# A change to a kernel

A Trainium2 kernel in Tile for eight cores. Each change is traced through the code before it is run; then its result is given, and at the end why.

## The inputs

From the reference program:

~~~python
D_MODEL = 1024
BATCH = 1
SEQ = 512
DEPTH = 1
CHUNK = 64
N_META = 16
QBLK = 128
SB_HEADS = 8
SB_HEAD_DIM = D_MODEL // SB_HEADS
DF_HEADS = 8
DF_HEAD_DIM = D_MODEL // (2 * DF_HEADS)
SB_W = SB_HEADS * SB_HEAD_DIM
DF_QK_W = DF_HEADS * 2 * DF_HEAD_DIM
DF_V_W = DF_HEADS * 2 * DF_HEAD_DIM
IN_W = 3 * SB_W + 2 * DF_QK_W + DF_V_W
D_FF = -(-(8 * D_MODEL) // (3 * 256)) * 256
EPS = 1e-6
kernel_name = 'hybrid_stickbreak_diffattn_block'
_drawn_inputs = setup_float32
def setup_float32(seed: int = 0) -> dict:
    key = jax.random.key(0)
    ks = jax.random.split(key, 20)
    f32 = jnp.float32
    nrm = lambda k, shape, scale: (jax.random.normal(k, shape, f32) * scale)
    gain = lambda k, shape: 1.0 + 0.05 * jax.random.normal(k, shape, f32)
    return {
        'x': jax.random.normal(ks[0], (BATCH, SEQ, D_MODEL), f32),
        'meta': nrm(ks[1], (N_META, D_MODEL), 1.0),
        'norm_mix_g': gain(ks[2], (DEPTH, D_MODEL)),
        'w_in': nrm(ks[3], (DEPTH, D_MODEL, IN_W), D_MODEL ** -0.5),
        'w_gate': nrm(ks[4], (DEPTH, D_MODEL, 2 * D_MODEL), D_MODEL ** -0.5),
        'b_gate': nrm(ks[5], (DEPTH, 2 * D_MODEL), 0.1),
        'lam_q1': nrm(ks[6], (DEPTH, DF_HEAD_DIM), 0.1),
        'lam_k1': nrm(ks[7], (DEPTH, DF_HEAD_DIM), 0.1),
        'lam_q2': nrm(ks[8], (DEPTH, DF_HEAD_DIM), 0.1),
        'lam_k2': nrm(ks[9], (DEPTH, DF_HEAD_DIM), 0.1),
        'subln_g': gain(ks[10], (DEPTH, 2 * DF_HEAD_DIM)),
        'w_br_sb': nrm(ks[11], (DEPTH, SB_W, D_MODEL), SB_W ** -0.5),
        'w_br_df': nrm(ks[12], (DEPTH, DF_V_W, D_MODEL), DF_V_W ** -0.5),
        'w_out': nrm(ks[13], (DEPTH, D_MODEL, D_MODEL), D_MODEL ** -0.5),
        'norm_ffn_g': gain(ks[14], (DEPTH, D_MODEL)),
        'w_ffn_gate': nrm(ks[15], (DEPTH, D_MODEL, D_FF), D_MODEL ** -0.5),
        'w_ffn_up': nrm(ks[16], (DEPTH, D_MODEL, D_FF), D_MODEL ** -0.5),
        'w_ffn_down': nrm(ks[17], (DEPTH, D_FF, D_MODEL), D_FF ** -0.5),
        'norm_final_g': gain(ks[18], (D_MODEL,)),
    }
def setup_float32(seed=0):
    import zlib
    import numpy as np
    out = dict(_drawn_inputs(seed))
    spreads = {}
    factors = {'lam_q1': 172.336, 'lam_k2': 200.0, 'lam_k1': 8.0}
    for name, (base, spread) in spreads.items():
        noise = np.random.default_rng([zlib.crc32(name.encode()), seed]).standard_normal(out[name].shape)
        drawn = base * np.exp(spread * noise) if base else spread * noise
        out[name] = __import__('jax').numpy.asarray(drawn.astype(out[name].dtype))
    for name, factor in factors.items():
        out[name] = (out[name] * factor).astype(out[name].dtype)
    return out
def setup_inputs():
    return {k: jnp.asarray(v).astype(jnp.bfloat16) for k, v in setup_float32(0).items()}
~~~

## The kernel

This version passes the check below.

~~~python
from contextlib import ExitStack
import concourse.bass as bass
from concourse import mybir
from concourse.masks import make_identity
BF = mybir.dt.bfloat16
F32 = mybir.dt.float32
AF = mybir.ActivationFunctionType
ALU = mybir.AluOpType
AX = mybir.AxisListType
ENG = mybir.EngineType
ALL = ("core_a", "core_b", "hbm")
NEG = -1.0e30
EPS = 1e-6
LNEXP = "natural_log_exp_and_others"
def input_shard_spec():
    return {
        "w_gate": (None, None, ALL),
        "b_gate": (None, ALL),
        "w_ffn_gate": (None, None, ALL),
        "w_ffn_up": (None, None, ALL),
        "w_ffn_down": (None, ALL, None),
    }
def kernel(tc, ins, outs):
    nc = tc.nc
    V, S, G, T, Y = nc.vector, nc.scalar, nc.gpsimd, nc.tensor, nc.sync
    pid = nc.partition_id()
    x, meta = ins["x"], ins["meta"]
    HB = [(0, 128), (128, 128), (256, 96)]
    with (
        tc.sbuf_pool(name="const", bufs=1) as cp,
        tc.sbuf_pool(name="work", bufs=2) as wp,
        tc.psum_pool(name="ps", bufs=4) as pp,
    ):
        def bank(shape=(128, 512), dt=F32):
            return pp.tile(list(shape), dt, name="bank", tag="bank")
        def bankb(shape=(128, 512), dt=F32):
            return pp.tile(list(shape), dt, name="bankb", tag="bankb")
        r_gate = cp.tile([128, 2, 8, 64], BF, name="r_gate")
        r_sb = cp.tile([128, 8, 64], BF, name="r_sb")
        r_df = cp.tile([128, 8, 64], BF, name="r_df")
        r_hn = [cp.tile([128, 8, 2, 64], BF, name=f"r_hn{h}") for h in range(4)]
        r_rs = cp.tile([128, 8, 64], F32, name="r_rs")
        r_dn = [cp.tile([128, 2, 512], BF, name=f"r_dn{i}") for i in range(4)]
        r_y = cp.tile([128, 2, 8, 256], BF, name="r_y")
        xt = [cp.tile([128, 1024], BF, name=f"xt{i}") for i in range(5)]
        vecs = cp.tile([32, 128], BF, name="vecs")
        V.memset(vecs[:], 0.0)
        wv = cp.tile([128, 8, 256], BF, name="wv", tag="u1")
        wgt = cp.tile([128, 8, 256], BF, name="wgt", tag="u2")
        w_in = {n: cp.tile([128, 8, 128], BF, name=f"w_{n}") for n in ("qs", "ks", "qd", "kd")}
        lamv = cp.tile([128, 4, 64], BF, name="lamv")
        def load_in(dst, s):
            Y.dma_start(out=dst, in_=ins["w_in"][0, :, bass.ds(pid * 128 + s * 1024, 128)].rearrange("(k p) c -> p k c", p=128))
        def load_full(name, tagged=None):
            t = cp.tile([128, 8, 1024], BF, name=f"w_{name}")
            for q in range(4):
                Y.dma_start(out=t[:, 2 * q:2 * q + 2, :],
                            in_=ins[name][0, 256 * q:256 * q + 256, :].rearrange("(k p) c -> p k c", p=128))
            return t
        with tc.manual_schedule(engines={ENG.SP}):
            Y.dma_start(out=xt[0][16:128, :], in_=x[0, 0:112, :])
            Y.dma_start(out=xt[0][0:16, :], in_=meta[:, :])
            Y.dma_start(out=vecs[0:8, :], in_=ins["norm_mix_g"][0].rearrange("(k p) -> k p", p=128))
            Y.dma_start(out=xt[1][:], in_=x[0, 112:240, :])
            Y.dma_start(out=xt[2][:], in_=x[0, 240:368, :])
            Y.dma_start(out=xt[3][:], in_=x[0, 368:496, :])
            Y.dma_start(out=xt[4][0:16, :], in_=x[0, 496:512, :])
            load_in(w_in["ks"][:], 1)
            load_in(w_in["qs"][:], 0)
            load_in(w_in["qd"][:], 3)
            load_in(w_in["kd"][:], 4)
            load_in(wv[:, :, 0:128], 2)
            load_in(wv[:, :, 128:256], 5)
            Y.dma_start(out=vecs[8:16, :], in_=ins["norm_ffn_g"][0].rearrange("(k p) -> k p", p=128))
            Y.dma_start(out=vecs[16:18, :], in_=ins["b_gate"][0].rearrange("(k p) -> k p", p=128))
            Y.dma_start(out=vecs[18:19, :], in_=ins["subln_g"][:, :])
            for i, n in enumerate(("lam_q1", "lam_k1", "lam_q2", "lam_k2")):
                Y.dma_start(out=lamv[:, i, :], in_=ins[n][0:1, :].to_broadcast([128, 64]))
            Y.dma_start(out=wgt[:], in_=ins["w_gate"][0].rearrange("(k p) c -> p k c", p=128))
            xo = cp.tile([64, 1024], BF, name="xo")
            Y.dma_start(out=xo[:], in_=x[0, bass.ds(pid * 64, 64), :])
            gfin = cp.tile([64, 256], BF, name="gfin")
            Y.dma_start(out=gfin[:], in_=ins["norm_final_g"].rearrange("(g f) -> g f", g=4).unsqueeze(0).to_broadcast([16, 4, 256]))
            wbs = load_full("w_br_sb")
            wbd = load_full("w_br_df")
            wo = load_full("w_out")
        idb = cp.tile([128, 128], BF, name="idb")
        make_identity(nc, idb[:])
        onesf = cp.tile([128, 128], F32, name="onesf")
        G.memset(onesf[:], 1.0)
        idf = cp.tile([128, 128], F32, name="idf")
        V.tensor_copy(idf[:], idb[:])
        epst = cp.tile([128, 1], F32, name="epst")
        V.memset(epst[:], EPS)
        zsel = cp.tile([128, 2, 2, 16, 4], BF, name="zsel")
        rsel = cp.tile([128, 4, 2, 32, 2], BF, name="rsel")
        hbz = cp.tile([128, 2, 4, 4, 16, 2], BF, name="hbz")
        ssf = cp.tile([64, 4], F32, name="ssf")
        junkb = cp.tile([128, 512], BF, name="junkb")
        V.memset(junkb[:], 0.0)
        ssq = cp.tile([128, 5], F32, name="ssq")
        V.memset(ssq[:], 1.0)
        nones = cp.tile([128, 128], BF, name="nones")
        G.memset(nones[:], -1.0)
        ntri = cp.tile([128, 128], BF, name="ntri")
        G.affine_select(out=ntri[:], in_=nones[:], pattern=[[-1, 128]], compare_op=ALU.is_gt,
                        fill=0.0, base=0, channel_multiplier=1)
        zer = cp.tile([128, 144], BF, name="zer")
        G.memset(zer[:], 0.0)
        cmask = cp.tile([128, 144], BF, name="cmask")
        G.affine_select(out=cmask[:], in_=zer[:], pattern=[[1, 144]], compare_op=ALU.is_gt,
                        fill=NEG, base=0, channel_multiplier=-1)
        vv = cp.tile([128, 5, 256], BF, name="vv")
        G.memset(vv[:, 4, :], 0.0)
        ks = cp.tile([128, 640], BF, name="ks")
        G.memset(ks[:, 528:640], 0.0)
        stab = cp.tile([128, 8], F32, name="stab")
        for h in range(8):
            G.memset(stab[:, h:h + 1], 2.0 ** -(h + 1))
        slope = cp.tile([128, 1], F32, name="slope")
        G.tensor_copy(slope[:], stab[:, bass.ds(pid, 1)])
        qa = [cp.tile([128, 512], BF, name=f"qa{c}") for c in range(2)]
        ka = [cp.tile([128, 528], BF, name=f"ka{c}") for c in range(2)]
        G.memset(ka[0][64:128, :], 0.0)
        G.memset(ka[0][64:65, 256:512], 256.0)
        G.memset(ka[0][64:65, 512:528], 512.0)
        G.iota(ka[0][96:97, 0:512], pattern=[[0, 2], [1, 256]], base=0, channel_multiplier=0, allow_small_or_imprecise_dtypes=True)
        G.iota(ka[0][96:97, 512:528], pattern=[[1, 16]], base=0, channel_multiplier=0, allow_small_or_imprecise_dtypes=True)
        G.tensor_copy(ka[1][64:97, :], ka[0][64:97, :])
        for c in range(2):
            G.tensor_copy(qa[c][64:97, :], slope[64:97, 0:1].to_broadcast([33, 512]))
        dist = cp.tile([128, 128], F32, name="dist")
        G.iota(dist[:], pattern=[[1, 128]], base=0, channel_multiplier=-1, allow_small_or_imprecise_dtypes=True)
        G.tensor_scalar(dist[:], dist[:], 0.0, -2.0, op0=ALU.max, op1=ALU.mult)
        corr = cp.tile([128, 128], BF, name="corr")
        G.tensor_scalar(corr[:], dist[:], slope[:, 0:1], None, op0=ALU.mult)
        G.memset(corr[0:64, 64:128], NEG)
        onesb = cp.tile([128, 128], BF, name="onesb")
        G.memset(onesb[:], 1.0)
        G.memset(hbz[:], 0.0)
        G.memset(zsel[:], 0.0)
        emod = cp.tile([128, 16], F32, name="emod")
        G.tensor_copy(emod[:], idf[:, 0:16])
        for r in range(1, 8):
            G.tensor_tensor(out=emod[:], in0=emod[:], in1=idf[:, 16 * r:16 * r + 16], op=ALU.add)
        G.memset(rsel[:], 0.0)
        for q in range(2):
            G.tensor_copy(rsel[:, :, q, :, q], idb[:].rearrange("p (i j) -> p i j", j=32))
            for h in range(2):
                G.tensor_copy(zsel[:, h, q, :, 2 * h + q], emod[:])
        quad = cp.tile([64, 16], F32, name="quad")
        idq = idf[0:64, 0:64].rearrange("p (a g) -> p g a", g=4)
        G.tensor_tensor(out=quad[:], in0=idq[:, 0, :], in1=idq[:, 1, :], op=ALU.add)
        for g in (2, 3):
            G.tensor_tensor(out=quad[:], in0=quad[:], in1=idq[:, g, :], op=ALU.add)
        pair = cp.tile([64, 16, 4], F32, name="pair")
        G.tensor_scalar(pair[:], quad[:].unsqueeze(2).to_broadcast([64, 16, 4]), 2.0 ** -10, None, op0=ALU.mult)
        def rsqrt(out, in_, n):
            S.activation(out, in_, AF.Ln, bias=epst[0:n, 0:1])
            S.activation(out, out, AF.Exp, scale=-0.5)
        with tc.collective(
            replica_groups=[list(range(8))],
            shared_outs=[t[:] for t in (r_gate, r_sb, r_df, *r_hn, r_rs, *r_dn, r_y)],
            sems=17,
        ) as cc, tc.manual_schedule(engines={ENG.PE, ENG.Activation}):
            def send(i, out, in_, **kw):
                inc = cc.remote_dma_broadcast_einops(out, in_, remote_sem=cc.sems[i], **kw)
                cc.wait_inc(cc.sems[i], inc, acquire=[out])
            S.preload_act_table_set(LNEXP)
            xg = cp.tile([128, 8, 528], BF, name="xg", tag="u3")
            rstd = cp.tile([128, 5], F32, name="rstd")
            rbc = cp.tile([128, 528], F32, name="rbc")
            vt = cp.tile([128, 32], F32, name="vt")
            gmix, gffn, bg = vt[:, 0:8], vt[:, 8:16], vt[:, 16:18]
            vtm = cp.tile([128, 8], F32, name="vtm")
            def warm(n):
                pw_ = bankb()
                for _ in range(n):
                    T.matmul(pw_[:], lhsT=junkb[:, 0:128], rhs=junkb[:], start=True, stop=True)
            warm(5)
            pv = bank((128, 32), BF)
            T.transpose(pv[:, 0:8], vecs[0:8, :], idb[0:8, 0:8])
            V.tensor_copy(vtm[:], pv[:, 0:8])
            def nrow(i):
                return 128 if i < 4 else 16
            def x_stage(i):
                n = nrow(i)
                pt = bank((128, 8, 128), BF)
                for k in range(8):
                    T.transpose(pt[:, k, 0:n], xt[i][0:n, 128 * k:128 * k + 128], idb[0:n, 0:n])
                V.tensor_tensor(out=xg[:, :, 128 * i:128 * i + n], in0=pt[:, :, 0:n],
                                in1=vtm[:].unsqueeze(2).to_broadcast([128, 8, n]), op=ALU.mult)
                junk = wp.tile([128, 1024], BF, name="junk", tag="junk")
                S.activation(junk[0:n, :], xt[i][0:n, :], AF.Square, scale=1.0 / 32, accum_out=ssq[0:n, i:i + 1])
            def v_stage(i):
                n = nrow(i)
                pvv = bank((128, 256))
                for k in range(8):
                    T.matmul(pvv[0:n, :], lhsT=xg[:, k, 128 * i:128 * i + n], rhs=wv[:, k, :],
                             start=k == 0, stop=k == 7)
                V.tensor_scalar(vv[0:n, i, :], pvv[0:n, :], rstd[0:n, i:i + 1], None, op0=ALU.mult)
            for i in range(5):
                x_stage(i)
            rsqrt(rstd[:], ssq[:], 128)
            dg = cp.tile([128, 5, 128], F32, name="dg", tag="s_dn3")
            V.tensor_tensor(out=dg[:], in0=idf[:].unsqueeze(1).to_broadcast([128, 5, 128]),
                            in1=rstd[:].unsqueeze(2).to_broadcast([128, 5, 128]), op=ALU.mult)
            def proj(w, lo_, n):
                p = bank()
                for k in range(8):
                    T.matmul(p[:, 0:n], lhsT=w[:, k, :], rhs=xg[:, k, lo_:lo_ + n], start=k == 0, stop=k == 7)
                return p
            qs = cp.tile([128, 512], BF, name="qs")
            pks = [proj(w_in["ks"], 264 * a, 264) for a in range(2)]
            pr = [bankb(), bankb()]
            for i in range(5):
                n = nrow(i)
                T.matmul(pr[i // 4][:, 128 * (i % 4):128 * (i % 4) + n], lhsT=onesf[0:n, :], rhs=dg[0:n, i, 0:n], start=True, stop=True,
                         skip_group_check=True)
            S.copy(rbc[:, 0:512], pr[0][:])
            S.copy(rbc[:, 512:528], pr[1][:, 0:16])
            S.preload_act_table_set("softplus")
            pqs = proj(w_in["qs"], 16, 512)
            for a in range(2):
                V.tensor_tensor(out=ks[:, 264 * a:264 * a + 264], in0=pks[a][:, 0:264], in1=rbc[:, 264 * a:264 * a + 264], op=ALU.mult)
            V.scalar_tensor_tensor(out=qs[:], in0=pqs[:], scalar=128.0 ** -0.5, in1=rbc[:, 16:528], op0=ALU.mult, op1=ALU.mult)
            p = proj(w_in["qd"], 16, 512)
            for c in range(2):
                V.scalar_tensor_tensor(out=qa[c][0:64, :], in0=p[64 * c:64 * c + 64, :], scalar=0.125,
                                       in1=rbc[64 * c:64 * c + 64, 16:528], op0=ALU.mult, op1=ALU.mult)
            q0 = [0, 112, 240, 368, 496]
            zt = [f()[:] for f in (bank, bankb, bankb)]
            place = [(0, 0), (1, 0), (2, 0), (2, 272), (1, 400)]
            spf = [cp.tile([128, 512], F32, name=f"spf{i}", tag=f"v{i}") for i in range(3)]
            spb = [cp.tile([128, 512], BF, name=f"spb{i}") for i in range(3)]
            la = [cp.tile([128, 512], F32, name=f"la{i}", tag=f"y{i}") for i in range(3)]
            aT = [cp.tile([128, 512], BF, name=f"aT{i}") for i in range(3)]
            width = [512, 416, 416]
            def zs(tiles, j, lo_=0):
                b, o = place[j]
                return tiles[b][:, o + lo_:o + 512 - q0[j]]
            for j in (1, 2, 3, 4, 0):
                n = 512 - q0[j]
                T.matmul(zs(zt, j), lhsT=ks[:, 128 * j:128 * j + 128], rhs=qs[:, q0[j]:512], start=j <= 2, stop=False, skip_group_check=True)
                b, o = place[j]
                m0, m = (16, 112) if j == 0 else (0, min(128, n))
                T.matmul(zt[b][:, o:o + m], lhsT=idb[:], rhs=cmask[:, m0:m0 + m], start=False, stop=True, skip_group_check=True)
            for b in (1, 2, 0):
                S.activation(spf[b][:, 0:width[b]], zt[b][:, 0:width[b]], AF.Softplus)
                V.tensor_copy(spb[b][:, 0:width[b]], spf[b][:, 0:width[b]])
            S.preload_act_table_set(LNEXP)
            for a in range(2):
                p = proj(w_in["kd"], 264 * a, 264)
                for c in range(2):
                    V.tensor_tensor(out=ka[c][0:64, 264 * a:264 * a + 264], in0=p[64 * c:64 * c + 64, 0:264],
                                    in1=rbc[64 * c:64 * c + 64, 264 * a:264 * a + 264], op=ALU.mult)
            T.transpose(pv[:], vecs[:], idb[0:32, 0:32])
            V.tensor_copy(vt[:], pv[:])
            gsub = cp.tile([128, 1], F32, name="gsub")
            V.tensor_scalar(gsub[:], vt[:, 18:19], 0.8, None, op0=ALU.mult)
            lsum = cp.tile([128, 2], F32, name="lsum")
            lj = wp.tile([128, 64], F32, name="lj")
            for c in range(2):
                V.scalar_tensor_tensor(out=lj[:], in0=lamv[:, 2 * c, :], scalar=1.0, in1=lamv[:, 2 * c + 1, :],
                                       op0=ALU.mult, op1=ALU.mult, accum_out=lsum[:, c:c + 1])
            lex = cp.tile([128, 2], F32, name="lex")
            S.activation(lex[:], lsum[:], AF.Exp)
            nlam = cp.tile([128, 1], F32, name="nlam")
            V.scalar_tensor_tensor(out=nlam[:], in0=lex[:, 1:2], scalar=-0.2, in1=lex[:, 0:1], op0=ALU.add, op1=ALU.subtract)
            s_df = cp.tile([128, 512], BF, name="s_df")
            st = [{} for _ in range(4)]
            def df_scores(i):
                n = 144 + 128 * i
                n1 = min(n, 512)
                d0 = n - 128
                dn = n1 - d0
                sc = [bankb(), bankb()]
                rem = bank((128, 2, 16)) if i == 3 else None
                for c in range(2):
                    ql = qa[c][0:97, 128 * i:128 * i + 128]
                    T.matmul(sc[c][:, 0:n1], lhsT=ql, rhs=ka[c][0:97, 0:n1], start=True, stop=False, skip_group_check=True)
                    T.matmul(sc[c][:, d0:n1], lhsT=idb[:], rhs=corr[:, 0:dn], start=False, stop=True, skip_group_check=True)
                    if i == 3:
                        T.matmul(rem[:, c, :], lhsT=ql, rhs=ka[c][0:97, 512:528], start=True, stop=False, skip_group_check=True)
                        T.matmul(rem[:, c, :], lhsT=idb[:], rhs=corr[:, dn:128], start=False, stop=True, skip_group_check=True)
                nmx = wp.tile([128, 4], F32, name="nmx", bufs=4)
                for c in range(2):
                    V.tensor_reduce(out=nmx[:, c:c + 1], in_=sc[c][:, 0:n1], axis=AX.X, op=ALU.max, negate=True)
                if i == 3:
                    V.tensor_reduce(out=nmx[:, 2:4], in_=rem[:], axis=AX.X, op=ALU.max, negate=True)
                    V.tensor_tensor(out=nmx[:, 0:2], in0=nmx[:, 0:2], in1=nmx[:, 2:4], op=ALU.min)
                st[i].update(n=n, n1=n1, sc=sc, rem=rem, nmx=nmx)
            def df_exp(i):
                s = st[i]
                n1, nmx, rem, sc = s["n1"], s["nmx"], s["rem"], s["sc"]
                pe = wp.tile([128, 2, 528], BF, name="pe", tag="pe", bufs=4)
                den = wp.tile([128, 4], F32, name="den", bufs=4)
                for c in range(2):
                    S.activation(pe[:, c, 0:n1], sc[c][:, 0:n1], AF.Exp, bias=nmx[:, c:c + 1], accum_out=den[:, c:c + 1])
                    if i == 3:
                        S.activation(pe[:, c, 512:528], rem[:, c, :], AF.Exp, bias=nmx[:, c:c + 1], accum_out=den[:, 2 + c:3 + c])
                s.update(pe=pe, den=den)
            def df_norm(i):
                den = st[i]["den"]
                if i == 3:
                    V.tensor_tensor(out=den[:, 0:2], in0=den[:, 0:2], in1=den[:, 2:4], op=ALU.add)
                rd = wp.tile([128, 2], F32, name="rd")
                V.reciprocal(rd[:], den[:, 0:2])
                V.tensor_tensor(out=rd[:, 1:2], in0=rd[:, 1:2], in1=nlam[:], op=ALU.mult)
                dgs = wp.tile([128, 2, 128], BF, name="dgs")
                for c in range(2):
                    V.tensor_scalar(dgs[:, c, :], idb[:], rd[:, c:c + 1], None, op0=ALU.mult)
                st[i].update(dgs=dgs)
            def df_trans(i):
                df_norm(i)
                s = st[i]
                pe, dgs = s["pe"], s["dgs"]
                nt = i + 2
                wT = wp.tile([128, 5, 128], BF, name="wT")
                pw = bank((128, 4, 128))
                pw2 = bank((128, 128)) if nt == 5 else None
                for t in range(nt):
                    m = 128 if t < nt - 1 else 16
                    dst = pw[0:m, t, :] if t < 4 else pw2[0:m, :]
                    for c in range(2):
                        T.matmul(dst, lhsT=pe[:, c, 128 * t:128 * t + m], rhs=dgs[:, c, :], start=c == 0, stop=c == 1)
                nf = nt - 1
                V.tensor_copy(wT[:, 0:nf, :], pw[:, 0:nf, :])
                V.tensor_copy(wT[0:16, nf, :], pw[0:16, nf, :] if nf < 4 else pw2[0:16, :])
                s.update(wT=wT, nt=nt)
            def df_out(i):
                s = st[i]
                nt, wT = s["nt"], s["wT"]
                pod = bank((128, 128))
                for t in range(nt):
                    m = 128 if t < nt - 1 else 16
                    T.matmul(pod[:], lhsT=wT[0:m, t, :], rhs=vv[0:m, t, 128:256], start=t == 0, stop=t == nt - 1)
                oss = wp.tile([128, 2], F32, name="oss")
                oj = wp.tile([128, 128], F32, name="oj")
                S.activation(oj[:], pod[:], AF.Square, scale=128.0 ** -0.5, accum_out=oss[:, 0:1])
                rsqrt(oss[:, 1:2], oss[:, 0:1], 128)
                on = wp.tile([128, 128], BF, name="on")
                S.activation(on[:], pod[:], AF.Copy, scale=oss[:, 1:2])
                s.update(on=on)
            def df_fin(i):
                pot = bank((128, 128), BF)
                T.transpose(pot[:], st[i]["on"][:], idb[:])
                V.tensor_scalar(s_df[:, 128 * i:128 * i + 128], pot[:], gsub[:, 0:1], None, op0=ALU.mult)
            v_stage(0)
            df_scores(3)
            df_exp(3)
            for j in (1, 2, 3, 4, 0):
                for j2 in range(j, 5):
                    T.matmul(zs(zt, j, q0[j2] - q0[j]), lhsT=(ntri if j2 == j else nones)[:], rhs=zs(spb, j2),
                             start=False, stop=j2 == 4, skip_group_check=True)
            for b in (1, 2, 0):
                V.tensor_tensor(out=la[b][:, 0:width[b]], in0=zt[b][:, 0:width[b]], in1=spf[b][:, 0:width[b]], op=ALU.subtract)
                S.activation(aT[b][:, 0:width[b]], la[b][:, 0:width[b]], AF.Exp)
            v_stage(1)
            df_scores(2)
            df_exp(2)
            v_stage(2)
            v_stage(3)
            v_stage(4)
            s_gate = [cp.tile([128, 8, 64], BF, name=f"s_gate{j}") for j in range(2)]
            pgt = {}
            def gate_proj(j, half):
                if half == 0:
                    pgt[j] = bank()
                for k in range(4 * half, 4 * half + 4):
                    T.matmul(pgt[j][:], lhsT=wgt[:, k, 128 * j:128 * j + 128], rhs=xg[:, k, 16:528], start=k == 0, stop=k == 7, skip_group_check=True)
            def gate_fin(j):
                gt = wp.tile([128, 512], F32, name="gt", tag="gt")
                V.tensor_tensor(out=gt[:], in0=pgt[j][:], in1=rbc[:, 16:528], op=ALU.mult)
                V.tensor_scalar(gt[:], gt[:], bg[:, j:j + 1], -80.0, op0=ALU.add, op1=ALU.max)
                S.activation(gt[:], gt[:], AF.Exp, scale=-1.0)
                S.activation(gt[:], gt[:], AF.Ln, bias=onesf[:, 0:1])
                S.activation(s_gate[j][:], gt[:].rearrange("p (s t) -> p s t", s=8), AF.Exp, scale=-1.0)
            def gate_send(j):
                send((2, 14)[j], r_gate[:, j, :, :], s_gate[j][:], rearrange="R p S t -> S p R t")
            df_scores(1)
            df_exp(1)
            gate_proj(0, 0)
            gate_proj(0, 1)
            df_trans(3)
            po = bank()
            for j in range(5):
                T.matmul(po[:, q0[j]:512], lhsT=vv[:, j, 0:128], rhs=zs(aT, j), start=j == 0, stop=j == 4, skip_group_check=True)
            s_sb = cp.tile([128, 512], BF, name="s_sb")
            V.tensor_copy(s_sb[:], po[:])
            send(0, r_sb[:], s_sb[:].rearrange("p (s t) -> p s t", s=8), rearrange="R p S t -> S p R t")
            df_scores(0)
            df_exp(0)
            df_out(3)
            df_trans(2)
            gate_fin(0)
            gate_send(0)
            with tc.issue_after(cc.last_trigger.ins):
                wfg = cp.tile([128, 8, 352], BF, name="wfg")
                G.dma_start(out=wfg[:], in_=ins["w_ffn_gate"][0].rearrange("(k p) c -> p k c", p=128))
            gate_proj(1, 0)
            df_out(2)
            df_trans(1)
            gate_proj(1, 1)
            df_fin(3)
            df_out(1)
            df_trans(0)
            df_fin(2)
            df_out(0)
            gate_fin(1)
            df_fin(1)
            def branch(py, w, r, ms):
                for m in ms:
                    for k in range(8):
                        T.matmul(py[:, m % py.shape[1], :], lhsT=w[:, k, 128 * m:128 * m + 128], rhs=r[:, k, :], start=k == 0, stop=k == 7)
            pys = bank((128, 8, 64))
            branch(pys, wbs, r_sb, range(4))
            df_fin(0)
            send(1, r_df[:], s_df[:].rearrange("p (s t) -> p s t", s=8), rearrange="R p S t -> S p R t")
            with tc.issue_after(cc.last_trigger.ins):
                wfu = cp.tile([128, 8, 352], BF, name="wfu")
                G.dma_start(out=wfu[:], in_=ins["w_ffn_up"][0].rearrange("(k p) c -> p k c", p=128))
            gate_send(1)
            branch(pys, wbs, r_sb, range(4, 8))
            dve = ExitStack()
            dve.enter_context(tc.manual_schedule(engines={ENG.DVE}))
            ph = [f((128, 2, 64)) for f in (bank, bank, bank, bankb)]
            for m in range(8):
                T.matmul(ph[m // 2][:, m % 2, :], lhsT=xo[:, 128 * m:128 * m + 128], rhs=idb[0:64, 0:64], start=m % 2 == 0, stop=False, skip_group_check=True)
            warm(3)
            mg0 = cp.tile([128, 8, 64], F32, name="mg0", tag="v0")
            V.tensor_tensor(out=mg0[:].rearrange("p (r j) t -> p r j t", j=2), in0=r_gate[:, :, 0:4, :].rearrange("p j r t -> p r j t"),
                            in1=pys[:].rearrange("p (r j) t -> p r j t", j=2), op=ALU.mult)
            mb = cp.tile([128, 8, 64], BF, name="mb")
            for h in range(2):
                hs = slice(4 * h, 4 * h + 4)
                pyd = bankb((128, 4, 64))
                branch(pyd, wbd, r_df, range(4 * h, 4 * h + 4))
                mg1 = wp.tile([128, 4, 64], F32, name="mg1")
                V.tensor_tensor(out=mg1[:].rearrange("p (r j) t -> p r j t", j=2),
                                in0=r_gate[:, :, 4 + 2 * h:6 + 2 * h, :].rearrange("p j r t -> p r j t"),
                                in1=pyd[:].rearrange("p (r j) t -> p r j t", j=2), op=ALU.mult)
                V.tensor_tensor(out=mb[:, hs, :], in0=mg0[:, hs, :], in1=mg1[:], op=ALU.add)
            def out_proj(ms, ks_):
                for m in ms:
                    for k in ks_:
                        T.matmul(ph[m // 2][:, m % 2, :], lhsT=wo[:, k, 128 * m:128 * m + 128], rhs=mb[:, k, :], start=False, stop=k == 7, skip_group_check=True)
            out_proj(range(8), range(4))
            s_hn = cp.tile([128, 8, 64], BF, name="s_hn")
            hsq = cp.tile([128, 8, 64], BF, name="hsq")
            pss = bankb((128, 64))
            for g in range(4):
                hs = slice(2 * g, 2 * g + 2)
                p = ph[g][:]
                out_proj(range(2 * g, 2 * g + 2), range(4, 8))
                V.tensor_tensor(out=s_hn[:, hs, :], in0=p, in1=gffn[:, hs].unsqueeze(2).to_broadcast([128, 2, 64]), op=ALU.mult)
                send((3, 4, 15, 16)[g], r_hn[g][:], s_hn[:, hs, :], repeat="R p k t -> S p R k t")
                S.activation(hsq[:, hs, :], p, AF.Square, scale=1.0 / 32)
            for g in range(4):
                h = g // 2
                V.tensor_copy(hbz[:, h, 2 * (g % 2):2 * (g % 2) + 2, :, :, h], ph[g][:].rearrange("p k (i a) -> p k i a", a=16))
            warm(2)
            for k in range(8):
                T.matmul(pss[:], lhsT=onesb[:], rhs=hsq[:, k, :], start=k == 0, stop=k == 7)
            hr = cp.tile([128, 64], F32, name="hr")
            rsqrt(hr[:], pss[:], 128)
            send(5, r_rs[:], hr[:], repeat="R p t -> S p R t")
            with tc.issue_after(cc.last_trigger.ins):
                wfd = cp.tile([128, 3, 1024], BF, name="wfd")
                G.dma_start(out=wfd[:, 0:2, :], in_=ins["w_ffn_down"][0, 0:256, :].rearrange("(k p) c -> p k c", p=128))
                G.dma_start(out=wfd[0:96, 2, :], in_=ins["w_ffn_down"][0, 256:352, :])
            S.preload_act_table(AF.Silu)
            prs = bank()
            for h in range(2):
                for k in range(4):
                    T.matmul(prs[:, 128 * k:128 * k + 128], lhsT=hbz[:, h, k, :, :, :].rearrange("p i a h -> p (i a h)"), rhs=idb[:],
                             start=h == 0 and k == 0, stop=h == 1, skip_group_check=True)
            res = cp.tile([128, 512], BF, name="res")
            V.tensor_copy(res[:], prs[:])
            hid = cp.tile([128, 3, 512], BF, name="hid", tag="u3")
            rs = r_rs[:].rearrange("p r t -> p (r t)")
            acc = []
            for b in range(3):
                f = bankb if b < 2 else bank
                acc.append((f()[:], f()[:]))
            def ffn(b, g):
                o, m = HB[b]
                for w, t in zip((wfg, wfu), acc[b]):
                    for k in g:
                        T.matmul(t[0:m, :], lhsT=w[:, k, o:o + m], rhs=r_hn[k // 2][:, :, k % 2, :], start=k == 0, stop=k == 7, skip_group_check=True)
            for g in ((0, 1), (2, 3)):
                for b in range(3):
                    ffn(b, g)
            rcol = cp.tile([128, 4], F32, name="rcol")
            rj = wp.tile([128, 8, 16], F32, name="rj", tag="gt")
            for i in range(4):
                V.scalar_tensor_tensor(out=rj[:], in0=r_rs[:, :, 16 * i:16 * i + 16], scalar=1.0,
                                       in1=idf[:].rearrange("p (r a) -> p r a", a=16), op0=ALU.mult, op1=ALU.mult,
                                       accum_out=rcol[:, i:i + 1])
            for b, (o, m) in enumerate(HB):
                ffn(b, range(4, 8))
                tg = wp.tile([128, 512], F32, name="tg", tag="gt")
                sg = wp.tile([128, 512], F32, name="sg", tag="pe", bufs=4)
                V.tensor_tensor(out=tg[0:m, :], in0=acc[b][0][0:m, :], in1=rs[0:m, :], op=ALU.mult)
                S.activation(sg[0:m, :], tg[0:m, :], AF.Silu)
                V.tensor_tensor(out=hid[0:m, b, :].rearrange("p (i r a) -> p r i a", r=8, a=16),
                                in0=acc[b][1][0:m, :].rearrange("p (r i a) -> p r i a", r=8, a=16),
                                in1=sg[0:m, :].rearrange("p (r i a) -> p r i a", r=8, a=16), op=ALU.mult)
            S.preload_act_table_set(LNEXP)
            V.memset(ssf[:], 0.0)
            pds = {}
            def down(i, bs):
                if i not in pds:
                    f = bank if i == 0 else bankb
                    pds[i] = (f(), f())
                for h in range(2):
                    for b in bs:
                        o, m = HB[b]
                        T.matmul(pds[i][h][:], lhsT=hid[0:m, b, 128 * i:128 * i + 128], rhs=wfd[0:m, b, 512 * h:512 * h + 512],
                                 start=b == 0, stop=b == 2, skip_group_check=True)
            def exchange(i):
                s_dn = cp.tile([128, 2, 512], BF, name=f"s_dn{i}", tag=("u1", "u2", "v1", "v2")[i])
                V.tensor_scalar(s_dn[:, 0, :], pds[i][0][:], rcol[:, i:i + 1], None, op0=ALU.mult)
                S.activation(s_dn[:, 1, :], pds[i][1][:], AF.Copy, scale=rcol[:, i:i + 1])
                send(6 + i, r_dn[i][:], s_dn[:], rearrange="R (S a) h f -> S (R a) h f")
            s_y = cp.tile([128, 2, 256], BF, name="s_y")
            ov = outs[0][0].rearrange("(r i a) (g f) -> i (a g) r f", i=4, a=16, g=4)
            pf = []
            def final_sum(i):
                pf.append(bank((64, 256)))
                p = pf[i][:]
                for q in range(2):
                    cs = slice(256 * q, 256 * q + 256)
                    T.matmul(p, lhsT=rsel[:, i, q, :, :].rearrange("p j e -> p (j e)"), rhs=res[:, cs], start=q == 0, stop=False, skip_group_check=True)
                for q in range(2):
                    cs = slice(256 * q, 256 * q + 256)
                    for h in range(2):
                        T.matmul(p, lhsT=zsel[:, h, q, :, :].rearrange("p a g -> p (a g)"), rhs=r_dn[i][:, h, cs], start=False,
                                 stop=q == 1 and h == 1, skip_group_check=True)
                fj = wp.tile([64, 256], BF, name="fj", tag="gt")
                S.activation(fj[:], pf[i][:], AF.Square, accum_out=ssf[:, i:i + 1])
            def final_out(i):
                pr_ = slice(64 * (i % 2), 64 * (i % 2) + 64)
                pq = bankb((64, 1))
                T.matmul(pq[:], lhsT=pair[:].rearrange("p a g -> p (a g)"), rhs=ssf[:, i:i + 1], start=True, stop=True)
                rf = wp.tile([64, 1], F32, name="rf")
                rsqrt(rf[:], pq[:], 64)
                V.scalar_tensor_tensor(out=s_y[pr_, i // 2, :], in0=pf[i][:], scalar=rf[:, 0:1], in1=gfin[:], op0=ALU.mult, op1=ALU.mult)
                send(10 + i, r_y[pr_, i // 2, :, :], s_y[pr_, i // 2, :], repeat="R p f -> S p R f")
            def store(i):
                Y.dma_start(out=ov[i], in_=r_y[64 * (i % 2):64 * (i % 2) + 64, i // 2, :, :])
            down(0, (0, 1))
            down(1, (0, 1))
            down(0, (2,))
            exchange(0)
            down(1, (2,))
            exchange(1)
            down(2, (0, 1, 2))
            exchange(2)
            final_sum(0)
            down(3, (0, 1, 2))
            exchange(3)
            final_sum(1)
            final_out(0)
            final_sum(2)
            final_out(1)
            final_out(2)
            final_sum(3)
            final_out(3)
            for i in range(4):
                store(i)
            dve.close()
~~~

## The check

Each version is built for the chip and then run in the instruction-level simulator with its race detector on. The run must end, and the outputs must be finite and agree with the reference within bounds. A version can fail by a data race, a semaphore race, a deadlock, NaN or inf, wrong values, a read of memory that it has not written, or a refusal by the build. The simulator fills memory that was never written with NaN and refuses most reads of bytes that still belong to an earlier tile. Tile gives a tile its slot at its first write; tiles of one tag take their slots in the order in which the code first writes them, while other ready work may be reordered; a deadlock over slots is found when the kernel is built.

## Change 1, to the kernel above

~~~diff
--- before.py
+++ after.py
@@ -42,31 +42,29 @@
         r_rs = cp.tile([128, 8, 64], F32, name="r_rs")
         r_dn = [cp.tile([128, 2, 512], BF, name=f"r_dn{i}") for i in range(4)]
         r_y = cp.tile([128, 2, 8, 256], BF, name="r_y")
-        xt = [cp.tile([128, 1024], BF, name=f"xt{i}") for i in range(5)]
+        xT = cp.tile([128, 8, 512], BF, name="xT")
+        mt = cp.tile([16, 1024], BF, name="mt")
         vecs = cp.tile([32, 128], BF, name="vecs")
         V.memset(vecs[:], 0.0)
         wv = cp.tile([128, 8, 256], BF, name="wv", tag="u1")
         wgt = cp.tile([128, 8, 256], BF, name="wgt", tag="u2")
         w_in = {n: cp.tile([128, 8, 128], BF, name=f"w_{n}") for n in ("qs", "ks", "qd", "kd")}
         lamv = cp.tile([128, 4, 64], BF, name="lamv")
-        def load_in(dst, s):
-            Y.dma_start(out=dst, in_=ins["w_in"][0, :, bass.ds(pid * 128 + s * 1024, 128)].rearrange("(k p) c -> p k c", p=128))
+        def load_in(dst, s, e=Y):
+            e.dma_start(out=dst, in_=ins["w_in"][0, :, bass.ds(pid * 128 + s * 1024, 128)].rearrange("(k p) c -> p k c", p=128))
         def load_full(name, tagged=None):
-            t = cp.tile([128, 8, 1024], BF, name=f"w_{name}")
+            t = cp.tile([128, 8, 1024], BF, name=f"w_{name}", tag=f"w_{name}")
             for q in range(4):
                 Y.dma_start(out=t[:, 2 * q:2 * q + 2, :],
                             in_=ins[name][0, 256 * q:256 * q + 256, :].rearrange("(k p) c -> p k c", p=128))
             return t
-        with tc.manual_schedule(engines={ENG.SP}):
-            Y.dma_start(out=xt[0][16:128, :], in_=x[0, 0:112, :])
-            Y.dma_start(out=xt[0][0:16, :], in_=meta[:, :])
-            Y.dma_start(out=vecs[0:8, :], in_=ins["norm_mix_g"][0].rearrange("(k p) -> k p", p=128))
-            Y.dma_start(out=xt[1][:], in_=x[0, 112:240, :])
-            Y.dma_start(out=xt[2][:], in_=x[0, 240:368, :])
-            Y.dma_start(out=xt[3][:], in_=x[0, 368:496, :])
-            Y.dma_start(out=xt[4][0:16, :], in_=x[0, 496:512, :])
-            load_in(w_in["ks"][:], 1)
-            load_in(w_in["qs"][:], 0)
+        with tc.manual_schedule(engines={ENG.SP, ENG.Activation}):
+            S.dma_start(out=vecs[0:8, :], in_=ins["norm_mix_g"][0].rearrange("(k p) -> k p", p=128))
+            S.dma_start(out=mt[:], in_=meta[:, :])
+            load_in(w_in["ks"][:], 1, S)
+            load_in(w_in["qs"][:], 0, S)
+            for c in range(4):
+                Y.dma_start_transpose(out=xT[:, 2 * c:2 * c + 2, :], in_=x[0, :, 256 * c:256 * c + 256])
             load_in(w_in["qd"][:], 3)
             load_in(w_in["kd"][:], 4)
             load_in(wv[:, :, 0:128], 2)
@@ -98,8 +96,6 @@
         ssf = cp.tile([64, 4], F32, name="ssf")
         junkb = cp.tile([128, 512], BF, name="junkb")
         V.memset(junkb[:], 0.0)
-        ssq = cp.tile([128, 5], F32, name="ssq")
-        V.memset(ssq[:], 1.0)
         nones = cp.tile([128, 128], BF, name="nones")
         G.memset(nones[:], -1.0)
         ntri = cp.tile([128, 128], BF, name="ntri")
@@ -183,15 +179,20 @@
             V.tensor_copy(vtm[:], pv[:, 0:8])
             def nrow(i):
                 return 128 if i < 4 else 16
-            def x_stage(i):
-                n = nrow(i)
-                pt = bank((128, 8, 128), BF)
-                for k in range(8):
-                    T.transpose(pt[:, k, 0:n], xt[i][0:n, 128 * k:128 * k + 128], idb[0:n, 0:n])
-                V.tensor_tensor(out=xg[:, :, 128 * i:128 * i + n], in0=pt[:, :, 0:n],
-                                in1=vtm[:].unsqueeze(2).to_broadcast([128, 8, n]), op=ALU.mult)
-                junk = wp.tile([128, 1024], BF, name="junk", tag="junk")
-                S.activation(junk[0:n, :], xt[i][0:n, :], AF.Square, scale=1.0 / 32, accum_out=ssq[0:n, i:i + 1])
+            xsq = cp.tile([128, 8, 528], BF, name="xsq", tag="w_w_out")
+            pm = bank((128, 8, 16), BF)
+            for k in range(8):
+                T.transpose(pm[:, k, :], mt[:, 128 * k:128 * k + 128], idb[0:16, 0:16])
+            V.tensor_tensor(out=xg[:, :, 0:16], in0=pm[:], in1=vtm[:].unsqueeze(2).to_broadcast([128, 8, 16]), op=ALU.mult)
+            S.activation(xsq[:, :, 0:16], pm[:], AF.Square)
+            for c in range(4):
+                for k in (2 * c, 2 * c + 1):
+                    V.tensor_scalar(xg[:, k, 16:528], xT[:, k, :], vtm[:, k:k + 1], None, op0=ALU.mult)
+                cs = slice(2 * c, 2 * c + 2)
+                if c % 2 == 0:
+                    S.activation(xsq[:, cs, 16:528], xT[:, cs, :], AF.Square)
+                else:
+                    V.tensor_tensor(out=xsq[:, cs, 16:528], in0=xT[:, cs, :], in1=xT[:, cs, :], op=ALU.mult)
             def v_stage(i):
                 n = nrow(i)
                 pvv = bank((128, 256))
@@ -199,26 +200,30 @@
                     T.matmul(pvv[0:n, :], lhsT=xg[:, k, 128 * i:128 * i + n], rhs=wv[:, k, :],
                              start=k == 0, stop=k == 7)
                 V.tensor_scalar(vv[0:n, i, :], pvv[0:n, :], rstd[0:n, i:i + 1], None, op0=ALU.mult)
-            for i in range(5):
-                x_stage(i)
-            rsqrt(rstd[:], ssq[:], 128)
-            dg = cp.tile([128, 5, 128], F32, name="dg", tag="s_dn3")
-            V.tensor_tensor(out=dg[:], in0=idf[:].unsqueeze(1).to_broadcast([128, 5, 128]),
-                            in1=rstd[:].unsqueeze(2).to_broadcast([128, 5, 128]), op=ALU.mult)
             def proj(w, lo_, n):
                 p = bank()
                 for k in range(8):
                     T.matmul(p[:, 0:n], lhsT=w[:, k, :], rhs=xg[:, k, lo_:lo_ + n], start=k == 0, stop=k == 7)
                 return p
             qs = cp.tile([128, 512], BF, name="qs")
-            pks = [proj(w_in["ks"], 264 * a, 264) for a in range(2)]
-            pr = [bankb(), bankb()]
+            pks = [bank(), bank()]
+            psq = [bankb(), bankb()]
+            for c in range(4):
+                for a in range(2):
+                    for k in (2 * c, 2 * c + 1):
+                        T.matmul(pks[a][:, 0:264], lhsT=w_in["ks"][:, k, :], rhs=xg[:, k, 264 * a:264 * a + 264], start=k == 0, stop=k == 7, skip_group_check=True)
+                for k in (2 * c, 2 * c + 1):
+                    T.matmul(psq[0][:], lhsT=onesb[:], rhs=xsq[:, k, 0:512], start=k == 0, stop=k == 7, skip_group_check=True)
+                    T.matmul(psq[1][:, 0:16], lhsT=onesb[:], rhs=xsq[:, k, 512:528], start=k == 0, stop=k == 7, skip_group_check=True)
+            for a, n in ((0, 512), (1, 16)):
+                r_ = rbc[:, 512 * a:512 * a + n]
+                S.activation(r_, psq[a][:, 0:n], AF.Ln, bias=epst[:, 0:1], scale=2.0 ** -10)
+                S.activation(r_, r_, AF.Exp, scale=-0.5)
             for i in range(5):
                 n = nrow(i)
-                T.matmul(pr[i // 4][:, 128 * (i % 4):128 * (i % 4) + n], lhsT=onesf[0:n, :], rhs=dg[0:n, i, 0:n], start=True, stop=True,
-                         skip_group_check=True)
-            S.copy(rbc[:, 0:512], pr[0][:])
-            S.copy(rbc[:, 512:528], pr[1][:, 0:16])
+                rd_ = wp.tile([128, 128], F32, name="rd_")
+                V.scalar_tensor_tensor(out=rd_[0:n, 0:n], in0=rbc[0:n, 128 * i:128 * i + n], scalar=1.0, in1=idf[0:n, 0:n],
+                                       op0=ALU.mult, op1=ALU.mult, accum_out=rstd[0:n, i:i + 1])
             S.preload_act_table_set("softplus")
             pqs = proj(w_in["qs"], 16, 512)
             for a in range(2):
~~~

### Trace

1. The hunks, in order.
 - Loads: `xt[0..4]` gives way to `xT` [128,8,512] BF and `mt` [16,1024] BF. `load_in` gains an engine argument. `load_full` gains `tag=f"w_{name}"`. The first loads move to the Activation queue, and x arrives by four `dma_start_transpose` on SP.
 - Constants: `ssq` and its memset go.
 - Stage: `x_stage` goes. `xsq` [128,8,528] BF appears with `tag="w_w_out"`, along with `pm` (tag `bank`) and new writes of `xg`.
 - Statistics: `dg` and `pr` go. `psq` (two `bankb`) holds the sums, `rbc` comes from Ln/Exp, and `rstd` is the diagonal of `rbc` through `rd_`.

2. Transposed loads. For c=0, `x[0, :, 0:256]` is [512,256]; its transpose has 256 rows of 512, which is `xT[:, 0:2, :]`. For c=3 the columns are 768:1024 and the destination is chunks 6:8. The dtype is 2 bytes, the target is SBUF, and the issuer is SP. The Trainium skill allows a plain DMA transpose only from SP or ACT, with 2-byte dtype and an SBUF destination; all three hold. All four come from one queue, so there is no second transposing stream.

3. Could remote writes overlap a transpose and close a cycle? A core's first `send` carries `s_sb` or an equally late tile, which depends on `xg`, hence on all four chunks of that core's `xT`. A core's own transposes have therefore finished before it sends anything, so neither kind of cycle forms.

4. `vecs`: `V.memset(vecs[:], 0.0)` precedes `S.dma_start(out=vecs[0:8, :]...)`, and the overlap is a tracked write after write. The first transpose reads rows 0:8 and the later full one reads all 32; rows 8:19 still arrive by the unchanged SP lines. `mt` is fully written by one DMA before the eight transposes with `idb[0:16, 0:16]`, whose outputs are [128,16].

5. `xg` coverage: columns 0:16 come from `pm`, columns 16:528 from `xT[:, k, :]` for k=0..7 (c=0 gives 0,1; c=3 gives 6,7). Every byte has a writer. `xsq` likewise: columns 0:16 from `pm`, then chunks 0,1 and 4,5 on Activation and chunks 2,3 and 6,7 on Vector. The names and ranges agree with the reads in `psq`.

6. PSUM counts. Tag `bank` has 4 slots: `pv`, `pm`, `pks[0]`, `pks[1]`. `pqs` then needs `pm`'s slot, released after the Vector multiply and the Activation Square. Tag `bankb`: `pw_`, `psq[0]`, `psq[1]`, with room left. The four accumulators are in four different banks, each with `start` only at k=0, so no start clears another open group. Width 512 in F32 is 2048 B, exactly one bank.

7. Values. `rbc` = exp(-0.5·ln(sum·2^-10 + eps)), the mean over 1024 features. Every partition row of `psq` holds the same sums because `onesb` is all ones. Multiplying rows 0:n of `rbc[..., 128i:128i+n]` by `idf` leaves the diagonal, so `rstd[p,i]` is token 128i+p. For i=4, n=16, and `v_stage(4)` reads only `rstd[0:16, 4:5]`. The numbers are right.

8. Space: removed are 5·2048 B of `xt`, 2560 B of `dg` (its tag has no other user), the two 2048 B `junk` slots and the 32 B slot of `ssq`. Added are 8192 B, 2048 B and two 512 B `rd_` slots. `xsq` is 8·528·2 = 8448 B inside a 16384 B slot. The total shrinks.

9. The shared slot. Who owns tag `w_w_out` first? `load_full("w_out")` names its tile's tag `w_w_out`, in pool `cp` with `bufs=1`: one slot. Its first write is the `Y.dma_start(out=t[:, 2 * q:2 * q + 2, :]` at `wo = load_full("w_out")`, inside the early SP block. `xsq`'s first write is `S.activation(xsq[:, :, 0:16], pm[:], AF.Square)`, well below it in the code. Does the diff move the `wo` load below `xsq`? No hunk touches that line; it stands before `idb`. Tiles of one tag are first written in code order, so `wo` takes the slot and `xsq` must wait for its release.

10. When is `wo` released? After its last reader, `lhsT=wo[:, k, 128 * m:128 * m + 128]` in `out_proj`. That matmul's `rhs` is `mb`, which comes from `r_gate`, `r_sb` and `r_df`; `r_sb` hangs on `s_sb`, hence on `qs` and `ks`, hence on `rbc`, hence on `psq`, hence on `xsq`. The loop is closed: `xsq` waits for `wo`'s last read, and that read waits for `xsq`.

11. Could reordering escape it? The PE order is fixed by `manual_schedule`: the `psq` matmuls stand before every `out_proj`, so PE alone repeats the cycle. Activation is also fixed, with `xsq`'s Square ahead of everything that makes the gates. A late `wo` load on SP would help only if it were written after `xsq`, which the code order contradicts. The other reused tags go the opposite way: `u3` holds `xg` then `hid`, and `v0` holds `spf0` then `mg0`, each early tile being written first.

12. Weighing: the transposed loads, coverage, banks and arithmetic close. The single-slot tag with the late-read weight written ahead of the early scratch is a cycle on every schedule, and such a slot deadlock is found while the kernel is built. The forecast is a deadlock.

Verdict before the run: it deadlocks (chance of passing: 4 in 100).

### Result

The version deadlocked.

~~~text
concourse.bass_interp.DeadlockException: Deadlock detected!
Tile xsq_282 (needed by I-293, InstActivation from kernel.py::187) is waiting for a slot of tag 'w_w_out' of pool 'const' (bufs=1); all of that tag's slots are held by w_w_out_170.
If the tiles on a line above must be live at the same time, raise bufs= for their tag or give some of them another tag.
Core 0, ins I-296, InstActivation from kernel.py::193 deadlocked waiting for instruction I-293, InstActivation from kernel.py::187 to start in instruction I-296
Core 0, ins I-302, InstActivation from kernel.py::193 deadlocked waiting for instruction I-296, InstActivation from kernel.py::193 to start in instruction I-302
Core 0, ins I-315, InstMatmult from kernel.py::216 deadlocked waiting for instruction I-296, InstActivation from kernel.py::193 to complete in instruction I-315
Core 0, ins I-315, InstMatmult from kernel.py::216 deadlocked waiting for instruction I-293, InstActivation from kernel.py::187 to complete in instruction I-315
Core 0, ins I-316, InstMatmult from kernel.py::217 deadlocked waiting for instruction I-296, InstActivation from kernel.py::193 to complete in instruction I-316
Core 0, ins I-316, InstMatmult from kernel.py::217 deadlocked waiting for instruction I-315, InstMatmult from kernel.py::216 to start in instruction I-316
Core 0, ins I-317, InstMatmult from kernel.py::216 deadlocked waiting for instruction I-296, InstActivation from kernel.py::193 to complete in instruction I-317
Core 0, ins I-317, InstMatmult from kernel.py::216 deadlocked waiting for instruction I-293, InstActivation from kernel.py::187 to complete in instruction I-317
Core 0, ins I-317, InstMatmult from kernel.py::216 deadlocked waiting for instruction I-315, InstMatmult from kernel.py::216 to start in instruction I-317
Core 0, ins I-317, InstMatmult from kernel.py::216 deadlocked waiting for instruction I-316, InstMatmult from /op
~~~

## Trying a fix

Steps 9 and 10 found it: `xsq_282`, needed by I-293 (kernel.py::187, the Square of `pm`), waits for the only slot of `w_w_out`, held by `w_w_out_170`, the `wo` load. I-296 and the matmuls from I-315 queue behind it; the message's end is cut.

~~~diff
--- before.py
+++ after.py
@@ -180,5 +180,5 @@
             def nrow(i):
                 return 128 if i < 4 else 16
-            xsq = cp.tile([128, 8, 528], BF, name="xsq", tag="w_w_out")
+            xsq = cp.tile([128, 8, 528], BF, name="xsq", tag="xsq_wfg")
             pm = bank((128, 8, 16), BF)
             for k in range(8):
@@ -402,5 +402,5 @@
             gate_send(0)
             with tc.issue_after(cc.last_trigger.ins):
-                wfg = cp.tile([128, 8, 352], BF, name="wfg")
+                wfg = cp.tile([128, 8, 352], BF, name="wfg", tag="xsq_wfg")
                 G.dma_start(out=wfg[:], in_=ins["w_ffn_gate"][0].rearrange("(k p) c -> p k c", p=128))
             gate_proj(1, 0)
~~~

`xsq` is now the first tile of its tag, and its last readers, the `psq` matmuls, precede the send that `wfg` follows, so the cycle is gone. The shared slot grows from 5632 to 8448 B, 2816 B more, inside the 5664 B that step 8's figures leave free. The main remaining risk is a fault hidden so far, above all the chunk order of `dma_start_transpose` into `xT`. A pass is more likely than not. Chance of passing: 77 in 100.

The patched version passed the check.

The pass confirms that the reversed tag order builds and runs, and with it the chunk order of `dma_start_transpose` into `xT`; the patched version was not run on a chip. The patch cures the fault. It gives up the borrowed space inside `wo`'s slot, for 2816 B more. No run tested writing the `wo` load below the `psq` matmuls instead, which would keep the shared tag.

## Why change 1 failed

The deciding rule is the one stated under The check: tiles of one tag are first written in the order in which the code writes them. With `bufs=1`, a later tile starts only after the earlier one's last use, so that use may not depend on the later tile. Before change 1 nothing could close such a loop here: `x_stage` squared into `junk` and shared no slot with a weight.

On a chip. The build stops while the instructions are being ordered, so no program exists and nothing reaches a chip.

The trace in hindsight. Steps 9 and 10 decided it, and step 11 adds that PE order alone repeats the cycle. The path from `out_proj` back to `psq` is read from the code; the printed message names only the tiles and the start of the queue.

The failing build tested none of the coverage and values of steps 2 to 8. The patched version keeps the transposed loads, the `pm` path, the Ln/Exp statistics and the `rd_` diagonal as change 1 wrote them, so its pass bears out their coverage, values and banks for the check. No second fault appeared. The pass does not settle step 3 for a chip: that step follows only the data sends, not the ready signals of the collective, which are remote semaphore writes too.

Step 8's recount also bears on the repair: 16928 B are removed and 11264 B added, and 5664 B remain. Growing the `wfg` slot to 8448 B takes 2816 B of that.

To carry over. When two tiles share a single-slot tag, compare their first writes in code order. Then check whether any use of the tile written first depends on the tile written later; if one does, the build deadlocks.
